# A change to a kernel

A Trainium2 kernel in raw Bass. Each change is traced through the code before it is run; then its result is given, and at the end why.

## The inputs

From the reference program:

~~~python
D_MODEL = 1024
BATCH = 1
SEQ = 512
DEPTH = 2
DEC_BATCH = 1
DEC_SEQ = 32
PAST_LEN = 256
CHUNK = 64
Q_BLOCK = 128
N_MEM = 256
MEM_HEADS = 4
MEM_HEAD = D_MODEL // MEM_HEADS
MEM_SCALE = MEM_HEAD ** -0.5
RG_WIDTH = D_MODEL // 4
RG_BLOCKS = 4
RG_BLOCK = RG_WIDTH // RG_BLOCKS
CONV_W = 4
LRU_C = 8.0
RW_HEADS = 4
RW_HEAD = 64
RW_WIDTH = RW_HEADS * RW_HEAD
RW_DECAY_LORA = 32
RW_A_LORA = 32
RW_G_LORA = 64
RW_IN = 3 * RW_WIDTH + RW_DECAY_LORA + RW_A_LORA + RW_G_LORA
RW_SPLITS = [RW_WIDTH, 2 * RW_WIDTH, 3 * RW_WIDTH, 3 * RW_WIDTH + RW_DECAY_LORA,
             3 * RW_WIDTH + RW_DECAY_LORA + RW_A_LORA]
GN_EPS = 64e-5
L2_EPS = 1e-12
MLA_HEADS = 8
QK_NOPE = 64
QK_ROPE = 32
V_HEAD = 64
Q_LORA = 256
KV_LORA = 128
MLA_IN = Q_LORA + KV_LORA + QK_ROPE
MLA_WIDTH = MLA_HEADS * V_HEAD
MLA_SCALE = (QK_NOPE + QK_ROPE) ** -0.5
ROPE_BASE = 10000.0
MIX_IN = 2 * RG_WIDTH + RW_IN + MLA_IN
MIX_SPLITS = [RG_WIDTH, 2 * RG_WIDTH, 2 * RG_WIDTH + RW_IN]
EPS = 1e-6
~~~

The reference program's inputs, by name, type and shape:

~~~text
x_prompt: float32 [1, 512, 1024]
x_sample: float32 [1, 32, 1024]
state_rg_conv: float32 [2, 1, 3, 256]
state_rg_h: float32 [2, 1, 256]
state_rw_shift: float32 [2, 1, 896]
state_rw_wkv: float32 [2, 1, 4, 64, 64]
cache_mla_ckv: float32 [2, 1, 256, 128]
cache_mla_krope: float32 [2, 1, 256, 32]
cache_mem_k: float32 [2, 1, 256, 4, 256]
cache_mem_v: float32 [2, 1, 256, 4, 256]
mem_prompt: float32 [1, 256, 1024]
norm_mix: float32 [2, 1024]
w_in: float32 [2, 1024, 1824]
rg_conv_w: float32 [2, 4, 256]
rg_conv_b: float32 [2, 256]
rg_wa: float32 [2, 4, 64, 64]
rg_ba: float32 [2, 256]
rg_wx: float32 [2, 4, 64, 64]
rg_bx: float32 [2, 256]
rg_lambda: float32 [2, 256]
rw_mu: float32 [2, 896]
rw_w0: float32 [2, 256]
rw_w2: float32 [2, 32, 256]
rw_a0: float32 [2, 256]
rw_a2: float32 [2, 32, 256]
rw_g2: float32 [2, 64, 256]
rw_k_k: float32 [2, 256]
rw_k_a: float32 [2, 256]
rw_r_k: float32 [2, 4, 64]
rw_gn_w: float32 [2, 256]
rw_gn_b: float32 [2, 256]
mla_q_norm: float32 [2, 256]
mla_kv_norm: float32 [2, 128]
mla_w_uq: float32 [2, 256, 8, 96]
mla_w_uk: float32 [2, 128, 8, 64]
mla_w_uv: float32 [2, 128, 8, 64]
w_out: float32 [2, 1024, 1024]
norm_mem: float32 [2, 1024]
norm_mem_kv: float32 [2, 1024]
mem_w_q: float32 [2, 1024, 4, 256]
mem_w_k: float32 [2, 1024, 4, 256]
mem_w_v: float32 [2, 1024, 4, 256]
mem_w_o: float32 [2, 4, 256, 1024]
norm_ffn: float32 [2, 1024]
ffn_w1: float32 [2, 1024, 4096]
ffn_w2: float32 [2, 4096, 1024]
norm_final: float32 [1024]
~~~

## The kernel

This version passes the check below. Parts that the changes do not touch are left out, as marked.

~~~python
import numpy as np
import concourse.bass as bass
from concourse import mybir
from contextlib import ExitStack
DEPTH, SEQ, DEC, PAST, D = 2, 512, 32, 256, 1024
T = SEQ + DEC
HALF = T // 2
KT = D // 128
MEM, MHEADS = 256, 4
RG_COLS, CONV = 2, 4
RGW = (CONV - 1) + SEQ + (CONV - 1) + DEC
XCW = RGW - (CONV - 1)
XH = XCW // 2 + 1
RWT = 7
RWW = 1 + SEQ + 1 + DEC
CH = 64
GRP = 128
NG = SEQ // GRP + 1
FR = SEQ + CH
NCH = FR // CH
HEADS, NOPE, ROPE = 8, 64, 32
# ... lines 22 to 24 left out
KEYS = T + PAST
# ... lines 26 to 43 left out
for _name, _w in (("wa", 256), ("wx", 256), ("low", 256), ("uq", 2 * HEADS * 128),
                  ("uk", HEADS * NOPE), ("uv", HEADS * 64), ("ckv", PAST), ("kr", PAST), ("S0", 128)):
# ... lines 46 to 50 left out
for _name, _w in (("ident", 128), ("ones", 128), ("bones", 128), ("mask2", 256), ("lev", 7 * CH),
                  ("id64", CH), ("cos", T), ("sin", T), ("reset", FR), ("maskk", SEQ), ("g_final", 8)):
# ... lines 53 to 55 left out
IN = ["x6", "g0", "g1", "x2", "x3", "x0", "x1", "gate0", "gate1", "cq0", "cq1", "ckv", "x4", "x5", "kr"]
# ... lines 57 to 78 left out
UNITS = [(h, b) for h in range(HEADS) for b in range(5)]
NORM_PARTS = [(0, 2 * GRP), (2 * GRP, T)]
NORM_UNITS = (34, 35, 36)
OUT_ROWS = (0, 1, 4, 5, 6, 7, 2, 3)
PIECES = [(0, T // 2), (T // 2, T), (0, SEQ), (SEQ, KEYS)]
# ... lines 84 to 91 stand in the diff
USES += [("w", len(UNITS) - 2), ("w", len(UNITS) - 1)]
MUNITS = [(h, b) for h in range(MHEADS) for b in range(5)]
MEM_STEPS = [("", 0)] * 18
for _u, (_h, _b) in enumerate(MUNITS):
    MEM_STEPS += [("score", _u), ("turn", _u - 1) if _u else ("", 0),
                  ("weigh", 4 * (_h - 1) + _b) if _h and _b < 4 else ("", 0)] + [("", 0)] * (_b == 4)
# ... lines 98 to 102 left out
def levels_of(g):
    return LEVELS if g < NG - 1 else DEC.bit_length() - 1
# ... lines 105 to 107 left out
def _rec_steps():
    lanes = []
    for groups in LANES:
# ... lines 111 to 116 left out
        lanes.append(lane)
# ... lines 118 to 120 left out
    for pair in zip(*lanes):
        slots += pair
# ... lines 123 to 125 left out
ATT_STEPS = 2 + 2 * len(UNITS) + 1
# ... lines 127 to 137 left out
PER_LAYER = {
# ... lines 139 to 145 left out
    "tok_T": NG, "tok_out": NG, "score_l": NG, "score_l_out": NG, "score_m": NG, "score_m_out": NG,
    "cross": CROSSES, "cross_out": CROSSES, "merge": CROSSES + NG, "merge_out": CROSSES + NG,
    "mv": NG, "mv_out": NG, "solve": NG, "solve_out": NG, "blocks": NG, "blocks_out": NG,
    "state_mm": NCH, "state_out": NCH, "y_out": NCH,
    "gn_sum": 4, "gn_mean": 2, "gn_sq": 2, "gn_var": 1, "gn_ln": 1, "gn_rstd": 2, "g_out": 2, "gn_gated": 2, "rw_y": 2,
# ... lines 151 to 158 stand in the diff
def build(nc, wall, lw_d, vec_d, cst_d, x_d, mem_d, mks_d, mvs_d, outs):
    F32, F32R = mybir.dt.float32, mybir.dt.float32r
    ALU = mybir.AluOpType
    ACT = mybir.ActivationFunctionType
    AX = mybir.AxisListType.X
    ctx = ExitStack()
    with ctx:
        base = nc.sbuf_base + -nc.sbuf_base % 32
        def place(name, col, shape, dtype):
            return nc.alloc_sbuf_tensor_at(name, shape, dtype, offset=base + 4 * col)
        def sem(name):
            return ctx.enter_context(nc.semaphore(name))
        ARENA = 53216
        col = {}
        def carve(at, limit, **shapes):
            got = []
            for name, shape in shapes.items():
                col[name] = at
                got.append(place(name, at, (128,) + shape, F32)[(slice(None),) * (len(shape) + 1)])
                at += int(np.prod(shape))
                at += -at % 8
            assert at - 7 <= limit, (at, limit)
            col["end"] = at
            return got
        xT, hT, ring, lw, vec, derv, cst, rs, stat, last_rows, mrs = carve(
            0, ARENA, xT=(8, T), hT=(8, T), ring=(RING, 8, 128), lw=(NLW,), vec=(DEPTH, NV), derv=(DEPTH, 12),
            cst=(NCST,), rs=(T,), stat=(64,), last_rows=(30,), mrs=(MEM,))
        FIX = col["end"]
        hL = place("hL", col["hT"], [128, 8, T], F32R)
# ... lines 188 to 190 left out
        MIX = FIX + 8 * T + 2 * SPLIT * 1024
        xs, kk, cq, ckv, kr, rg, gate, raw, ell, bneg, aq, ak, aP, aPT = carve(
            MIX, ARENA, xs=(RWT, FR), kk=(2, FR), cq=(2, T), ckv=(T,), kr=(T,), rg=(2, RGW), gate=(2, T),
            raw=(RWT, RWW), ell=(2, FR), bneg=(2, FR), aq=(2, T), ak=(2, KEYS), aP=(2, 512), aPT=(2, 512))
        ringR = place("ringR", col["ring"], [128, RING, 1024], F32R)
        lwL = place("lwL", col["lw"], [128, NLW], F32R)
        cqL = place("cqL", col["cq"], [128, 2, T], F32R)
        aqH = place("aqH", col["aq"], [128, 2, T], F32R)
# ... lines 199 to 204 stand in the diff
                                    et=(T,))
        gx, lat_sq, lat_r, e2 = carve(col["aq"], ARENA - 1096, gx=(2, T), lat_sq=(3, T), lat_r=(2, T), e2=(2, T))
        xc, = carve(ARENA - 1096, ARENA, xc=(2, XCW))
        rh = rgo = xc[:, :, 0:T]
        afr, bf, kf, be, ke = carve(FIX, MIX, afr=(2, 2, FR), bf=(2, FR), kf=(2, FR), be=(2, FR), ke=(2, FR))
        Lc, le = kf, ke
        one = dict(LG=(4, 128), MG=(4, 128), XX=(2, 4, CH), P=(4, CH))
        ctx0 = carve(col["end"], MIX, **one, TK=(3, 256), BK=(2, 256))
        S, = carve(col["end"], MIX, S=(3, 2, CH))
        ctx1 = carve(col["ell"], col["aq"], **{n + "1": v for n, v in one.items()})
        rstd_early, = carve(col["end"], col["aq"], rstd_early=(2, 2 * GRP))
        ctx1 += carve(col["rg"], col["gate"] + 64, TK1=(3, 256), decay=(NCH, 2))
        ctx1 += carve(col["kk"], col["cq"], BK1=(2, 256))
        decay = ctx1.pop(5)
        LG, MG, XX, P, TK, BK = ([a, b] for a, b in zip(ctx0, ctx1))
        yrw = hT[:, 2:4, :]
        mem32, = carve(MIX, ARENA, mem32=(8, MEM))
        msq, = carve(col["kk"], col["cq"], msq=(2, MEM))
        memL = place("memL", MIX, [128, 8, MEM], F32R)
        memH = place("memH", MIX + 8 * MEM, [128, 8, MEM], F32R)
        oT, mq, mks, mvs, mkp, mvp, mP, mPT, sq = carve(
            MIX, ARENA, oT=(8, T), mq=(8, T), mks=(8, MEM), mvs=(2, D), mkp=(8, MEM), mvp=(2, D), mP=(3, 256),
            mPT=(2, 2, T), sq=(2, T))
        hid, = carve(MIX, col["sq"], hid=(2, 8, T))
# ... lines 229 to 231 left out
        def C(name, a, b, rows=slice(0, 128)):
            return cst[rows, CST[name] + a:CST[name] + b]
        def V(l, name, i=0):
            return vec[:, l, VEC[name] + i:VEC[name] + i + 1]
        def W(name, a, b, rows=slice(0, 128)):
            return lw[rows, LW[name] + a:LW[name] + b]
        def bc(ap, n):
            return ap.unsqueeze(1).to_broadcast([ap.shape[0], n, ap.shape[-1]])
        def plain(ap):
            return ap.bitcast(F32)
        def pair(ap, n=2):
            return ap.rearrange("p (a b) -> p a b", a=n)
        ident, ones, bones = (C(n, 0, 128) for n in ("ident", "ones", "bones"))
        rows_of = [slice(0, 64), slice(64, 128)]
        rope, swap, chunk_rows = slice(64, 96), slice(96, 128), slice(QKD, MKD)
# ... lines 247 to 251 left out
        def bank(i, a=0, b=512):
            return PS[:, i * 512 + a:i * 512 + b]
# ... lines 254 to 264 left out
        vstep, astep, setup_abs, setup_exp, setup_vec = (
            sem(n) for n in ("vstep", "astep", "setup_abs", "setup_exp", "setup_vec"))
        s = {n: sem(n) for n in PER_LAYER}
        before = dict(sq_ready=8, sq_added=7, rms_sum=1, rms_rstd=1)
        def at(l, name, i=1):
            return before.get(name, 0) + l * PER_LAYER[name] + i
        def tile_no(l, st, i=0):
            return l * NT + TILE[(st, i)]
        def wait_tile(e, l, st, i):
            e.wait_ge(pe_done, tile_no(l, st, i) + 1)
        def wait_evac(e, l, st, i):
            eng, v = evac_value(l, TILE[(st, i)])
            e.wait_ge(evac[eng], v)
# ... lines 278 to 283 stand in the diff
            same = [u for u in USES[:USES.index(use)] if bank_of(u) == bank_of(use)]
            if not same:
                return
            kind, n = same[-1]
            if kind == "v":
                e.wait_ge(s["v_out"], at(l, "v_out", n + 1))
# ... lines 290 to 296 stand in the diff
            elif n % 4 < 2:
# ... lines 298 to 303 stand in the diff
            for program in (recurrence, attention):
                for _ in program:
                    pass
        def weighed(n):
            return bank(5, 0, n)
        def crossed(x, a=0, b=256):
            return bank(7, 256 * x + a, 256 * x + b)
        def two_banks(x, a, b, rows=slice(0, 128)):
            return PS[rows, 1024 * x:1024 * x + 1024].rearrange("p (h n) -> p h n", h=2)[:, :, a:b]
# ... lines 313 to 316 left out
        def uqH(l, h):
            return pair(ringR[:, slot_of_out(l, h % 2), T:T + 256])
        def uq(w, h):
            return w[:, LW["uq"]:LW["uq"] + 2 * HEADS * 128].rearrange("p (k h n) -> p k h n", k=2, h=HEADS)[:, :, h, :]
        def akL(l, j):
            return akL1[:, :] if j else ringR[:, slot_of_out(l, 2), 0:KEYS]
        def norm_sums(l, i, gate=False):
            if i == 0:
                return pair(bank(5))
            return two_banks((tile_no(l, "out") + (not gate)) % 2, 0, NORM_PARTS[1][1] - NORM_PARTS[1][0])
# ... lines 327 to 332 left out
        def live(g):
            return slice(0, 64 * len(chunks_of(g)))
        def far(g):
            return slice(0, 128) if len(chunks_of(g)) == 2 else rows_of[1]
        def frames(g, c):
            return slice(GRP * g + CH * c, GRP * g + CH * c + CH)
# ... lines 339 to 348 left out
        def _(e):
            def load(n):
# ... lines 351 to 353 left out
                if st == "out" and i < 2:
                    e.wait_ge(s["q_mm"], at(l, "q_mm", 2 * HEADS))
                elif st == "out" and i == 2:
                    e.wait_ge(s["a_score"], at(l, "a_score", 5 * (HEADS - 1)))
# ... lines 358 to 367 left out
            for k in range(8):
                e.wait_ge(y_ready, k + 1)
                e.dma_start(outs["y_out"][:, k, :], hT[:, k, :]).then_inc(stored["y"], 16)
            e.wait_ge(stored["y"], 16 * 8)
        @block.gpsimd
        def _(e):
# ... lines 374 to 383 left out
            for l in range(DEPTH):
# ... lines 385 to 392 left out
                e.tensor_copy(pair(last_rows[:, 26:30]), rh[:, :, SEQ - 1:T:DEC]).then_inc(s["rows_kept"], 1)
# ... lines 394 to 418 left out
                e.wait_ge(s["a_score"], at(l, "a_score", len(UNITS)))
# ... lines 420 to 442 left out
        def _(e):
            def mm(out, a, b, start=True, stop=True):
                return e.matmul(out, lhsT=a, rhs=b, start=start, stop=stop)
# ... lines 446 to 456 left out
            def beside_in(l, i):
                if i == 0:
                    rms(3 * l)
                elif i in (2, 3):
# ... lines 461 to 467 left out
                    rows = slice(32 * m, 32 * m + 32)
# ... lines 469 to 499 left out
            def dense_steps(l, st, group=None, h_from=0):
                for i in range(*((0, {"in": N_IN}.get(st, 8)) if group is None else (8 * group, 8 * group + 8))):
# ... lines 502 to 541 left out
                    if (st, i) == ("out", 1) and l == 0:
                        e.wait_ge(msq_added, 7)
                        mm(bank(6, 0, MEM), ones, msq[:, 0, :]).then_inc(mem_sum, 1)
# ... lines 545 to 549 left out
            for l in range(DEPTH):
# ... lines 551 to 667 left out
                def state(g, c):
# ... lines 669 to 674 left out
                    for t in range(2):
                        for h in range(2):
                            r = rows_of[h]
# ... lines 678 to 700 left out
                def norm_sum(i):
# ... lines 702 to 705 left out
                    for t in range(2):
                        last = mm(norm_sums(l, i)[:, t, :], bones, yrw[:, t, a:b])
                    last.then_inc(s["gn_sum"], 1)
                def norm_squares(i):
# ... lines 710 to 712 left out
                    for t in range(2):
                        last = mm(norm_sums(l, i)[:, t, :], bones, norm_rstd(i)[:, t, :])
                    last.then_inc(s["gn_sum"], 1)
                def norm_gate(i):
# ... lines 717 to 719 left out
                    for t in range(2):
                        last = mm(norm_sums(l, i, True)[:, t, :], W("low", 128 * t, 128 * t + 128, rows_of[1]),
                                  xs[64:128, 6, a:b])
# ... lines 723 to 725 left out
                def project(n):
                    h, p = n // 4, n % 4
                    wait_bank(e, l, ("p", n))
                    o = bank(bank_of(("p", n)))
                    a, b = PIECES[p]
                    if p < 2:
                        e.wait_ge(s["uq_lo"], at(l, "uq_lo", h + 1))
                        for k in range(2):
                            last = three(mm, o[:, 0:b - a], [uqH(l, h)[:, k, :], uq(lwL, h)[:, k, :]],
# ... lines 735 to 744 stand in the diff
                    if u == 0:
                        e.wait_ge(s["marks"], at(l, "marks"))
                    if b == 0:
                        e.wait_ge(s["q_out"], at(l, "q_out", 2 * h + 2))
                        e.wait_ge(s["k_out"], at(l, "k_out", 2 * h + 2))
                    wait_bank(e, l, ("s", u))
                    j = h % 2
                    if b < 4:
                        o, q, keys, rows = bank(bank_of(("s", u)), 0, 128 * b + 128), slice(128 * b, 128 * b + 128), \
                            slice(0, 128 * b + 128), slice(0, MKD)
                    else:
                        o, q, keys, rows = bank(bank_of(("s", u)), 0, KEYS - SEQ)[0:DEC, :], slice(SEQ, T), \
                            slice(SEQ, KEYS), slice(0, QKD)
                    mm(o, aqH[rows, j, q], akH[rows, j, keys], True, False)
                    mm(o, aqH[0:QKD, j, q], akL(l, j)[0:QKD, keys], False, False)
                    mm(o, aqL[0:QKD, j, q], akH[0:QKD, j, keys], False, True).then_inc(s["a_score"], 1)
                def turn(u):
                    h, b = UNITS[u]
                    e.wait_ge(s["a_norm"], at(l, "a_norm", u + 1))
                    if u:
                        e.wait_ge(s["a_T_out"], at(l, "a_T_out", u))
# ... lines 766 to 769 left out
                    else:
                        e.transpose(bank(6, 0, DEC)[0:DEC, :], aP[0:DEC, u % 2, 0:DEC], ident[0:DEC, 0:DEC])
                        for j in range(2):
                            last = e.transpose(bank(6, 128 * j + 128, 128 * j + 128 + DEC),
                                               aP[0:DEC, u % 2, DEC + 128 * j:DEC + 128 * j + 128],
                                               ident[0:DEC, 0:DEC])
                    last.then_inc(s["a_T"], 1)
                def weigh(u):
# ... lines 778 to 795 stand in the diff
                    for p in range(2):
                        project(p)
# ... lines 798 to 807 stand in the diff
                        if u:
                            turn(u - 1)
                        yield
                    turn(len(UNITS) - 1)
                    weigh(len(UNITS) - 2)
                    yield
                    weigh(len(UNITS) - 1)
                e.wait_ge(s["ckv_n"], at(l, "ckv_n"))
                e.wait_ge(s["bonus"], at(l, "bonus", 2))
                for kind, n in USES[:FIRST - 2]:
# ... lines 818 to 820 left out
                    src = ckv[:, 128 * n:128 * n + (128 if n < 4 else DEC)] if n < 5 else \
                        W("ckv", 128 * (n - 5), 128 * (n - 4))
                    wait_bank(e, l, ("v", n))
                    mm(bank(bank_of(("v", n)))[0:src.shape[-1], :], src, W("uv", 0, 512)).then_inc(s["v_mm"], 1)
# ... lines 825 to 833 left out
                def attention_mem():
                    for kind, n in MEM_STEPS:
                        if kind == "score":
# ... lines 837 to 844 left out
                            m = 128 if b < 4 else DEC
                            keys = mkp if b < 4 else mks
                            for j in range(2):
                                last = mm(bank(4 + u % 2, 0, MEM)[0:m, :], mq[:, 2 * h + j, 128 * b:128 * b + m],
                                          keys[:, 2 * h + j, :], j == 0, j == 1)
                            last.then_inc(s["m_score"], 1)
                        elif kind == "turn":
                            u, m = n, 128 if MUNITS[n][1] < 4 else DEC
# ... lines 853 to 859 left out
                        elif kind == "weigh":
                            h, i = n // 4, n % 4 // 2
                            va, a, b = ((mvp, 0, SEQ), (mvs, SEQ, T))[n % 2]
# ... lines 863 to 865 left out
                            for j in range(2):
                                last = mm(bank(7, 0, b - a), va[:, j, 256 * h + 128 * i:256 * h + 128 * i + 128],
# ... lines 868 to 879 left out
        def _(e):
            steps = 0
            def act(out, in_, f, **kw):
                return e.activation(out, in_, f, **kw)
# ... lines 884 to 888 left out
            def split(n):
# ... lines 890 to 892 left out
                act(wH[:, n % SPLIT], ring[:, n % RING], ACT.Copy).then_inc(w_hi, 1)
# ... lines 894 to 907 left out
            def scaled_hi(l, gain, k):
                act(hH[:, k, :], xT[:, k, :], ACT.Copy, scale=V(l, gain, k)).then_inc(s["h_hi"], 1)
            def mixed_hi(src, k):
                act(hH[:, k, :], src[:, k, :], ACT.Copy).then_inc(s["h_hi"], 1)
# ... lines 912 to 920 left out
            for l in range(DEPTH):
                def uq_hi(h):
# ... lines 923 to 927 left out
                    act(uqH(l, h), uq(lw, h), ACT.Copy).then_inc(s["uq_hi"], 1)
                for i in range(N_IN):
# ... lines 930 to 934 left out
                    elif i == 2:
                        e.wait_ge(s["low_ready"], at(l, "low_ready"))
                        act(xs[0:32, 6, 0:T], xs[0:32, 6, 0:T], ACT.Tanh)
                        act(xs[64:128, 6, 0:T], xs[64:128, 6, 0:T], ACT.Tanh, scale=0.5).then_inc(s["low_tanh"], 1)
# ... lines 939 to 950 left out
                    elif i == 6:
                        e.wait_ge(s["kk_raw"], at(l, "kk_raw"))
                        act(e1, kk[:, :, 0:T], ACT.Square).then_inc(s["kk_sq"], 1)
# ... lines 954 to 980 left out
                    elif i == 12:
                        wait_evac(e, l, "in", IN.index("ckv"))
                        act(lat_sq[:, 0:2, :], cq, ACT.Square)
                        act(lat_sq[:, 2, :], ckv, ACT.Square).then_inc(s["lat_sq"], 1)
                    elif i == 13:
# ... lines 986 to 990 left out
                        for k in range(2):
                            act(cqH(l, k), cq[:, k, :], ACT.Copy).then_inc(s["cq_hi"], 1)
# ... lines 993 to 1000 left out
                def tokens_out(g):
                    x, r = lane_of(g), live(g)
                    e.wait_ge(s["tok_T"], at(l, "tok_T", nth("tokens", g)))
                    act(TK[x][r, 0:2, :], pair(bank(2 * x))[r], ACT.Copy)
                    act(BK[x][r], pair(bank(2 * x + 1))[r], ACT.Copy).then_inc(s["tok_out"], 1)
                def merged_out(g, b):
                    x, r = lane_of(g), live(g)
                    e.wait_ge(s["merge"], at(l, "merge", nth("merge", g, b)))
                    if b < levels_of(g) - 1:
                        act(XX[x].rearrange("p a b n -> p a (b n)"), two_banks(x, 0, 256), ACT.Copy)\
                            .then_inc(s["merge_out"], 1)
                    else:
                        for c in chunks_of(g):
                            last = act(XX[x][rows_of[c], 1, :, :], pair(bank(2 * x + 1, 0, 256), 4)[rows_of[1 - c]],
                                       ACT.Copy)
                        last.then_inc(s["merge_out"], 1)
                        e.wait_ge(s["mv"], at(l, "mv", nth("solve", g)))
                        act(TK[x][r, 2, :], bank(2 * x, 256, 512)[r, :], ACT.Copy).then_inc(s["mv_out"], 1)
                def solved_out(g):
                    x, r = lane_of(g), live(g)
                    e.wait_ge(s["solve"], at(l, "solve", nth("solve", g)))
                    act(TK[x][r, 1:3, :], pair(bank(2 * x))[r], ACT.Copy).then_inc(s["solve_out"], 1)
# ... lines 1023 to 1029 left out
                            merged_out(g, b)
                        elif kind == "solve":
                            solved_out(g)
                        yield
                def norm_early(i):
                    if i == 1:
                        e.wait_ge(s["gn_mean"], at(l, "gn_mean", 1))
                        act(rstd_early, yrw[:, :, slice(*NORM_PARTS[0])], ACT.Square).then_inc(s["gn_sq"], 1)
                    elif i == 2:
                        link(act(rstd_early, rstd_early, ACT.Ln, scale=1.0 / 64, bias=K(C_GN)))
                        act(rstd_early, rstd_early, ACT.Exp, scale=-0.5).then_inc(s["gn_rstd"], 1)
                def sums_kept():
                    e.wait_ge(s["gn_sum"], at(l, "gn_sum", 2))
                    act(rstd_early, norm_sums(l, 0), ACT.Copy).then_inc(s["gn_var"], 1)
                def group_norm():
                    e.wait_ge(s["y_out"], at(l, "y_out", NCH))
                    split(tile_no(l, "out", 0))
                    mixed_hi(rgo, OUT_ROWS[0])
                    e.wait_ge(s["gn_mean"], at(l, "gn_mean", 2))
                    act(norm_rstd(1), yrw[:, :, slice(*NORM_PARTS[1])], ACT.Square).then_inc(s["gn_sq"], 1)
                    mixed_hi(rgo, OUT_ROWS[1])
                    mixed_hi(hT, OUT_ROWS[2])
# ... lines 1052 to 1055 left out
                    for k in OUT_ROWS[3:6]:
                        mixed_hi(hT, k)
                    split(tile_no(l, "out", 1))
                    e.wait_ge(s["rw_y"], at(l, "rw_y", 2))
                    for k in OUT_ROWS[6:]:
                        mixed_hi(hT, k)
                def queries_hi(n):
                    h, p = n // 4, n % 4
                    e.wait_ge(s["q_sum"], at(l, "q_sum", 2 * h + p + 1))
                    a, b = PIECES[p]
                    act(aqH[0:QKD, h % 2, a:b], hT[0:QKD, h % 2, a:b], ACT.Copy).then_inc(s["q_hi"], 1)
                def keys_hi(n):
# ... lines 1068 to 1101 stand in the diff
                            bias=stat[0:n, 18 + u % 2:19 + u % 2],
                            accum_out=stat[0:n, 20 + u % 2:21 + u % 2]).then_inc(s["a_exp"], 1)
                        if u == NORM_UNITS[0] + 1:
                            norm_early(1)
                        yield
                        if u == NORM_UNITS[2]:
                            norm_early(2)
                        if h + 1 < HEADS and b in (1, 2):
                            queries_hi(4 * (h + 1) + b - 1)
                        if h + 1 < HEADS and b in (2, 3):
# ... lines 1112 to 1114 left out
                        if h + 2 < HEADS and b == 3:
# ... lines 1116 to 1119 left out
                    turned_out(len(UNITS) - 1)
                    head_out(len(UNITS) - 2)
                    yield
                    head_out(len(UNITS) - 1)
                e.wait_ge(s["rows_kept"], at(l, "rows_kept", 2))
                for kind, j in USES[:FIRST - 2]:
# ... lines 1126 to 1130 left out
                    n = DEC if j == 4 else 128
                    e.wait_ge(s["v_mm"], at(l, "v_mm", j + 1))
                    act(values(j)[0:n, :], bank(bank_of(("v", j)))[0:n, :], ACT.Copy).then_inc(s["v_out"], 1)
# ... lines 1134 to 1136 left out
                for i in range(8):
# ... lines 1138 to 1148 left out
                    if i == 5:
                        e.wait_ge(s["mem_scaled"], at(l, "mem_scaled"))
                        act(memH[:, :, :], mem32, ACT.Copy).then_inc(s["mem_hi"], 1)
                    wait_evac(e, l, "out", i)
                    square(3 * l + 1, i)
                for st in ("mk", "mv"):
                    for i in range(8):
# ... lines 1156 to 1165 left out
                        if st == "mk":
                            act(mkp[:, i, :], bank(2 * (tile_no(l, st, i) % 2), 0, 256),
                                ACT.Copy).then_inc(evac["act"], 1)
                        else:
                            o = values_bank(l, i) * 512
                            act(mvp[:, :, 128 * i - 128:128 * i + 128], pair(PS[:, o:o + 1024])[:, :, 0:256],
                                ACT.Copy).then_inc(evac["act"], 1)
# ... lines 1173 to 1178 left out
                def attention_mem():
                    for kind, n in MEM_STEPS:
# ... lines 1181 to 1186 left out
                        elif kind == "turn":
# ... lines 1188 to 1190 left out
                            act(mPT[:, h % 2, :, 128 * b:128 * b + m], pair(bank(6, 0, 256))[:, :, 0:m],
                                ACT.Copy).then_inc(s["m_T_out"], 1)
                        elif kind == "weigh":
                            a, b = ((0, SEQ), (SEQ, T))[n % 2]
                            e.wait_ge(s["m_pv"], at(l, "m_pv", n + 1))
                            act(oT[:, n // 2, a:b], bank(7, 0, b - a), ACT.Copy).then_inc(s["m_o"], 1)
# ... lines 1197 to 1230 left out
        def _(e):
# ... lines 1232 to 1238 left out
            def split(n):
                e.wait_ge(w_hi, n + 1)
                tt(wL[:, n % SPLIT], ring[:, n % RING], plain(wH[:, n % SPLIT]), ALU.subtract).then_inc(w_lo, 1)
# ... lines 1242 to 1249 left out
            def mixed_lo(l, h_from, src, k, j):
                e.wait_ge(s["h_hi"], at(l, "h_hi", h_from + j + 1))
                tt(hL[:, k, :], src[:, k, :], plain(hH[:, k, :]), ALU.subtract).then_inc(s["h_ready"], 1)
# ... lines 1253 to 1286 left out
            for l in range(DEPTH):
# ... lines 1288 to 1293 left out
                def uq_lo(h):
                    e.wait_ge(s["uq_hi"], at(l, "uq_hi", h + 1))
                    tt(uq(lwL, h), uq(lw, h), plain(uqH(l, h)), ALU.subtract).then_inc(s["uq_lo"], 1)
                for i, name in enumerate(IN):
# ... lines 1298 to 1309 left out
                    if name[0] == "x":
                        tt(raw[:, t, 1:1 + SEQ], ps[:, 0:SEQ], rs[:, 0:SEQ], ALU.mult)
                        tt(raw[:, t, 2 + SEQ:RWW], ps[:, SEQ:T], rs[:, SEQ:T], ALU.mult).then_inc(evac["dve"], 1)
# ... lines 1313 to 1326 left out
                    elif name[:2] == "cq":
                        tt(cq[:, t, :], ps, rs, ALU.mult).then_inc(evac["dve"], 1)
                    elif name == "ckv":
                        tt(ckv, ps, rs, ALU.mult).then_inc(evac["dve"], 1)
# ... lines 1331 to 1336 left out
                    elif name[0:2] == "ga":
                        tt(gate[:, t, :], ps, rs, ALU.mult).then_inc(evac["dve"], 1)
                    else:
                        tt(rg[:, t, 3:3 + SEQ], ps[:, 0:SEQ], rs[:, 0:SEQ], ALU.mult)
                        tt(rg[:, t, 6 + SEQ:RGW], ps[:, SEQ:T], rs[:, SEQ:T], ALU.mult).then_inc(evac["dve"], 1)
# ... lines 1342 to 1361 left out
                    elif i == 7:
                        e.wait_ge(s["rg_ln"], at(l, "rg_ln"))
                        tt(ru, ru, xc, ALU.subtract).then_inc(s["rg_q"], 1)
# ... lines 1365 to 1382 left out
                    elif i == 10:
                        link(ts(gx, gx, 0.044715, 1.0, ALU.mult, ALU.add))
                        tt(gx, gx, gate, ALU.mult).then_inc(s["rg_gelu_in"], 1)
                    elif i == 11:
# ... lines 1387 to 1389 left out
                        stt(rgo, gate, 0.5, rh, ALU.mult, ALU.mult).then_inc(s["rg_done"], 1)
                    elif i == 12:
# ... lines 1392 to 1396 left out
                        stt(ckv, ckv, V(l, "kv_norm"), lat_r[:, 1, :], ALU.mult, ALU.mult).then_inc(s["ckv_n"], 1)
# ... lines 1398 to 1400 left out
                    elif i == 13:
                        e.wait_ge(s["rows_kept"], at(l, "rows_kept", 2))
                        for t in range(2):
                            e.wait_ge(s["rk_sum"], at(l, "rk_sum", t + 1))
                            tt(bonus[:, t, :], Q(2 + t), xs[:, 4 + t, 0:T], ALU.mult).then_inc(s["bonus"], 1)
                e.wait_ge(s["frames_zeroed"], at(l, "frames_zeroed"))
                def decay_sums(i):
# ... lines 1408 to 1416 left out
                    tt(by_chunk(le), by_chunk(Lc), end, ALU.subtract).then_inc(s["decay_cum"], 1)
                def factors(i):
# ... lines 1419 to 1426 left out
                    tt(afr[:, 1, :, :], xs[:, 0:2, :], afr[:, 1, :, :], ALU.mult).then_inc(s["factors"], 1)
# ... lines 1428 to 1461 left out
                def states_out(g, c):
# ... lines 1463 to 1465 left out
                    e.tensor_copy(S[:, 2 if n == NCH - 1 else (n + 1) % 2, :, :], pair(bank(2 * x + c, 128, 256))).then_inc(s["state_out"], 1)
# ... lines 1467 to 1486 left out
                def norm_mean(i):
                    y = yrw[:, :, slice(*NORM_PARTS[i])]
                    e.wait_ge(s["gn_sum"], at(l, "gn_sum", 2 * i + 1))
                    stt(y, norm_sums(l, i), -1.0 / 64, y, ALU.mult, ALU.add).then_inc(s["gn_mean"], 1)
                def norm_gated(i):
                    cols = slice(*NORM_PARTS[i])
# ... lines 1493 to 1500 left out
                def norm_end(i):
                    y = yrw[:, :, slice(*NORM_PARTS[i])]
                    e.wait_ge(s["gn_rstd"], at(l, "gn_rstd", i + 1))
                    link(tt(y, y, norm_rstd(i), ALU.mult))
                    tt(y, y, bonus[:, :, slice(*NORM_PARTS[i])], ALU.add).then_inc(s["rw_y"], 1)
                def group_norm():
# ... lines 1507 to 1509 left out
                    for j in range(8):
# ... lines 1511 to 1517 left out
                        mixed_lo(l, 8, hT if k >= 2 else rgo, k, j)
                def queries_out(n):
                    h, p = n // 4, n % 4
                    if h >= 2:
                        e.wait_ge(s["a_score"], at(l, "a_score", 5 * (h - 1)))
# ... lines 1523 to 1525 left out
                    q, ps = hT[:, h % 2, a:b], bank(bank_of(("p", n)), 0, b - a)
                    tt(q[0:QKD, :], ps[0:QKD, :], C("cos", a, b, slice(0, QKD)), ALU.mult)
# ... lines 1528 to 1530 left out
                def queries_lo(n):
# ... lines 1532 to 1534 left out
                    tt(aqL[0:QKD, h % 2, a:b], hT[0:QKD, h % 2, a:b], plain(aqH[0:QKD, h % 2, a:b]),
                       ALU.subtract).then_inc(s["q_out"], 1)
                def rotary_keys_lo(j):
                    tt(akL(l, j)[rope, 0:T], kr[rope, :], plain(akH[rope, j, 0:T]), ALU.subtract)
                    tt(akL(l, j)[rope, T:KEYS], W("kr", 0, PAST, rope), plain(akH[rope, j, T:KEYS]), ALU.subtract)
                def keys_lo(n):
# ... lines 1541 to 1548 stand in the diff
                    ts(stat[0:n, 18 + u % 2:19 + u % 2], stat[0:n, 16 + u % 2:17 + u % 2], -scale, None,
                       ALU.mult).then_inc(s[name + "_max"], 1)
                def normalise(u, name, p, n, nk):
                    e.wait_ge(s[name + "_exp"], at(l, name + "_exp", u + 1))
                    r = stat[0:n, 22 + u % 2:23 + u % 2]
                    link(e.reciprocal(r, stat[0:n, 20 + u % 2:21 + u % 2]))
                    m = p[0:n, u % 2, 0:nk]
                    ts(m, m, r, None, ALU.mult).then_inc(s[name + "_norm"], 1)
                def size(b):
                    return (128, 128 * b + 128) if b < 4 else (DEC, KEYS - SEQ)
                def attention():
                    for j in range(2):
                        e.tensor_copy(akH[rope, j, 0:T], kr[rope, :])
                        ins = e.tensor_copy(akH[rope, j, T:KEYS], W("kr", 0, PAST, rope))
# ... lines 1563 to 1571 left out
                    for u, (h, b) in enumerate(UNITS):
                        if u == 0:
                            queries_lo(1)
                        maximum(u, "a", *size(b), MLA_SCALE, bank_of(("s", u)))
# ... lines 1576 to 1583 left out
                        if h + 1 < HEADS and b < 2:
                            queries_out(n + b)
                        if h + 1 < HEADS and b in (2, 3):
                            queries_lo(n + b - 2)
                        if h + 2 < HEADS and b == 4:
# ... lines 1589 to 1592 left out
                        if h + 1 < HEADS and b in (2, 3):
# ... lines 1594 to 1598 left out
                for i in range(8):
# ... lines 1600 to 1606 left out
                    if i == 6:
                        e.wait_ge(s["mem_hi"], at(l, "mem_hi"))
                        tt(memL[:, :, :], mem32, plain(memH[:, :, :]), ALU.subtract).then_inc(s["memn"], 1)
# ... lines 1610 to 1672 left out
            for k in range(8):
                stt(hT[:, k, :], xT[:, k, :], C("g_final", k, k + 1), rs, ALU.mult, ALU.mult).then_inc(y_ready, 1)
# ... lines 1675 to 1679 left out
def _constants(norm_final):
    f = np.float32
    c = np.zeros((128, NCST), f)
    def put(name, a, rows=slice(0, 128)):
        c[rows, CST[name]:CST[name] + a.shape[1]] = a
    i = np.arange(128)
    row, col = i[:, None], i[None, :]
# ... lines 1687 to 1712 left out
def kernel(**inputs):
# ... lines 1714 to 1718 left out
    def rows(m):
# ... lines 1720 to 1727 left out
    def put(name, at, m, r=slice(0, 128)):
# ... lines 1729 to 1787 left out
    last = o["last_out"]
# ... lines 1789 to 1795 left out
    ckv = o["ckv_out"].transpose(0, 2, 1)[:, None]
# ... lines 1797 to 1802 left out
~~~

## The check

Each version is built for the chip and then run in the instruction-level simulator with its race detector on. The run must end, and the outputs must be finite and agree with the reference within bounds. A version can fail by a data race, a semaphore race, a deadlock, NaN or inf, wrong values, a read of memory that it has not written, or a refusal by the build. The simulator fills memory that was never written with NaN and refuses most reads of bytes that still belong to an earlier tile.

## Change 1, to the kernel above

~~~diff
--- before.py
+++ after.py
@@ -84,8 +84,10 @@
 USES = [("v", j) for j in range(7)] + [("p", p) for p in (2, 3, 0, 1)]
 FIRST = len(USES)
 for _u, (_h, _b) in enumerate(UNITS):
-    USES += [("s", _u)] + [("w", _u - 2)] * (_u > 1)
-    if _h + 1 < HEADS and _b < 4:
+    USES.append(("s", _u))
+    if _u > 1 and UNITS[_u - 2][0] % 2:
+        USES.append(("w", _u - 2))
+    if _h + 1 < HEADS and _b < (2 if _h % 2 == 0 else 4):
         USES.append(("p", 4 * (_h + 1) + _b))
     if _u in NORM_UNITS:
         USES.append(("g", NORM_UNITS.index(_u)))
@@ -151,8 +153,8 @@
     "lat_sq": 1, "lat_sum": 1, "lat_rstd": 1, "cq_n": 1, "ckv_n": 1, "kr_ready": 1,
     "cq_hi": 2, "cq_lo": 1, "uq_hi": HEADS, "uq_lo": HEADS, "marks": 1,
     "v_mm": 7, "v_out": 7, "q_mm": 2 * HEADS, "q_read": 2 * HEADS, "q_sum": 2 * HEADS, "q_hi": 2 * HEADS,
-    "q_out": 2 * HEADS, "k_mm": 2 * HEADS, "k_hi": 2 * HEADS, "k_out": 2 * HEADS,
-    "a_score": 40, "a_max": 40, "a_exp": 40, "a_norm": 40, "a_T": 40, "a_T_out": 40, "a_pv": 40, "a_o": 40,
+    "q_out": 2 * HEADS, "k_mm": HEADS, "k_kept": HEADS, "k_hi": 2 * HEADS, "k_out": 2 * HEADS,
+    "a_score": 40, "a_max": 40, "a_exp": 40, "a_norm": 40, "a_T": 40, "a_T_out": 40, "a_pv": 20, "a_o": 20,
     "m_score": 20, "m_max": 20, "m_exp": 20, "m_norm": 20, "m_T": 20, "m_T_out": 20, "m_pv": 16, "m_o": 16,
     "mem_scaled": 1, "mem_hi": 1, "memn": 1, "hid_sq": 32, "hid_hi": 32, "hid_lo": 32,
 }
@@ -199,6 +201,10 @@
         aqL = place("aqL", col["hT"], [128, 2, T], F32R)
         akH = place("akH", col["ak"], [128, 2, KEYS], F32R)
         akL1 = place("akL1", col["xs"], [128, KEYS], F32R)
+        aPTf, = carve(col["aPT"], ARENA, aPTf=(1024,))
+        odd_turned, = carve(col["kk"] + 512, col["cq"], odd_turned=(384,))
+        k_prompt, = carve(col["xs"] + 2 * FR, col["kk"], k_prompt=(SEQ,))
+        k_others, = carve(col["rg"] + 792, col["gate"] + 64, k_others=(KEYS - SEQ,))
         av, = carve(col["raw"] - 1024, col["ell"] - 2 * T, av=(7, 512))
         bonus, = carve(col["ell"] - 2 * T, col["ell"], bonus=(2, T))
         ra, rix, ru, e1, et = carve(col["aq"], ARENA - 1096, ra=(2, XCW), rix=(2, XCW), ru=(2, XCW), e1=(2, T),
@@ -278,6 +284,22 @@
         def bank_of(use):
             i = USES.index(use)
             return 4 + (i % 2 if i < FIRST else use[0] != "s")
+        def turned(u):
+            h, b = UNITS[u]
+            n = 128 * b + 128 if b < 4 else 3 * DEC
+            if h % 2:
+                return W("wa", 0, n) if b % 2 else odd_turned[:, 0:n]
+            if b == 3:
+                return W("uv", 0, n)
+            at_ = (0, 128, 384, 0, 768)[b]
+            return aPTf[:, at_:at_ + n]
+        def keys_kept(h, p):
+            if p == 3:
+                return k_others[0:64, :]
+            return W("wa", 0, SEQ, rows_of[0]) if h < 2 else k_prompt[0:64, :]
+        def weighed_no(u):
+            h, b = UNITS[u]
+            return 5 * (h // 2) + b + 1
         def values(j):
             return av[:, (j + 2) % 7, :]
         def wait_bank(e, l, use):
@@ -290,7 +312,7 @@
             elif kind == "s":
                 e.wait_ge(s["a_exp"], at(l, "a_exp", n + 1))
             elif kind == "w":
-                e.wait_ge(s["a_o"], at(l, "a_o", n + 1))
+                e.wait_ge(s["a_o"], at(l, "a_o", weighed_no(n)))
             elif kind == "g":
                 name = ("gn_mean", "gn_var", "gn_gated")[n]
                 e.wait_ge(s[name], at(l, name))
@@ -298,6 +320,7 @@
                 e.wait_ge(s["q_read"], at(l, "q_read", 2 * (n // 4) + n % 4 + 1))
             else:
                 e.wait_ge(s["k_out"], at(l, "k_out", 2 * (n // 4) + n % 4 - 1))
+                e.wait_ge(s["k_kept"], at(l, "k_kept", n // 4 + n % 4 - 1))
         def weave(recurrence, attention):
             for turn in TURNS:
                 next(recurrence if turn == "r" else attention, None)
@@ -735,10 +758,10 @@
                                          [cqH(l, k)[:, a:b], cqL[:, k, a:b]], k == 0, k == 1)
                         last.then_inc(s["q_mm"], 1)
                     elif p == 2:
-                        mm(o[0:64, :], W("uk", 64 * h, 64 * h + 64), ckv[:, 0:SEQ]).then_inc(s["k_mm"], 1)
+                        mm(o, W("uk", 64 * h, 64 * h + 128), ckv[:, 0:SEQ]).then_inc(s["k_mm"], 1)
                     else:
-                        mm(o[0:64, 0:DEC], W("uk", 64 * h, 64 * h + 64), ckv[:, SEQ:T])
-                        mm(o[0:64, DEC:DEC + PAST], W("uk", 64 * h, 64 * h + 64),
+                        mm(o[:, 0:DEC], W("uk", 64 * h, 64 * h + 128), ckv[:, SEQ:T])
+                        mm(o[:, DEC:DEC + PAST], W("uk", 64 * h, 64 * h + 128),
                            W("ckv", 0, PAST)).then_inc(s["k_mm"], 1)
                 def score(u):
                     h, b = UNITS[u]
@@ -778,18 +801,18 @@
                     h, b = UNITS[u]
                     e.wait_ge(s["a_T_out"], at(l, "a_T_out", u + 1))
                     wait_bank(e, l, ("w", u))
-                    rows = rows_of[h % 2]
+                    heads = ((h - 1, turned(u - 5)), (h, turned(u)))
                     if b < 4:
-                        o = weighed(128)[rows, :]
                         for j in range(b + 1):
-                            last = mm(o, values(j)[:, 64 * h:64 * h + 64], aPT[:, u % 2, 128 * j:128 * j + 128],
-                                      j == 0, j == b)
+                            for i, m in heads:
+                                last = mm(weighed(128)[rows_of[i % 2], :], values(j)[:, 64 * i:64 * i + 64],
+                                          m[:, 128 * j:128 * j + 128], j == 0, j == b)
                     else:
-                        o = weighed(DEC)[rows, :]
-                        mm(o, values(4)[0:DEC, 64 * h:64 * h + 64], aPT[0:DEC, u % 2, 0:DEC], True, False)
-                        for j in range(2):
-                            last = mm(o, values(5 + j)[:, 64 * h:64 * h + 64],
-                                      aPT[:, u % 2, 128 * j + 128:128 * j + 128 + DEC], False, j == 1)
+                        for j in range(3):
+                            for i, m in heads:
+                                r = slice(0, 128) if j else slice(0, DEC)
+                                last = mm(weighed(DEC)[rows_of[i % 2], :], values(4 + j)[r, 64 * i:64 * i + 64],
+                                          m[r, DEC * j:DEC * j + DEC], j == 0, j == 2)
                     last.then_inc(s["a_pv"], 1)
                 def attention():
                     e.wait_ge(s["cq_lo"], at(l, "cq_lo"))
@@ -798,10 +821,10 @@
                         yield
                     for u, (h, b) in enumerate(UNITS):
                         score(u)
-                        if u >= 2:
+                        if u >= 2 and UNITS[u - 2][0] % 2:
                             weigh(u - 2)
                         yield
-                        if h + 1 < HEADS and b < 4:
+                        if h + 1 < HEADS and b < (2 if h % 2 == 0 else 4):
                             project(4 * (h + 1) + b)
                         if u in NORM_UNITS:
                             norm_early(NORM_UNITS.index(u))
@@ -1068,34 +1091,37 @@
                     h, p = n // 4, n % 4
                     if h >= 2:
                         e.wait_ge(s["a_score"], at(l, "a_score", 5 * (h - 1)))
-                    e.wait_ge(s["k_mm"], at(l, "k_mm", 2 * h + p - 1))
                     a, b = PIECES[p]
-                    act(akH[0:64, h % 2, a:b], bank(bank_of(("p", n)), 0, b - a)[0:64, :],
-                        ACT.Copy).then_inc(s["k_hi"], 1)
+                    if h % 2:
+                        act(akH[0:64, 1, a:b], keys_kept(h - 1, p), ACT.Copy).then_inc(s["k_hi"], 1)
+                        return
+                    e.wait_ge(s["k_mm"], at(l, "k_mm", h + p - 1))
+                    o = bank(bank_of(("p", n)), 0, b - a)
+                    act(akH[0:64, 0, a:b], o[0:64, :], ACT.Copy).then_inc(s["k_hi"], 1)
+                    if h:
+                        e.wait_ge(s["k_out"], at(l, "k_out", 2 * h))
+                    act(keys_kept(h, p), o[64:128, :], ACT.Copy).then_inc(s["k_kept"], 1)
                 def turned_out(u):
                     h, b = UNITS[u]
                     e.wait_ge(s["a_T"], at(l, "a_T", u + 1))
                     if b < 4:
-                        last = act(aPT[:, u % 2, 0:128 * b + 128], bank(6, 0, 128 * b + 128), ACT.Copy)
+                        last = act(turned(u), bank(6, 0, 128 * b + 128), ACT.Copy)
                     else:
-                        act(aPT[0:DEC, u % 2, 0:DEC], bank(6, 0, DEC)[0:DEC, :], ACT.Copy)
-                        last = act(pair(aPT[:, u % 2, 128:384])[:, :, 0:DEC],
-                                   pair(bank(6, 128, 384))[:, :, 0:DEC], ACT.Copy)
+                        act(turned(u)[0:DEC, 0:DEC], bank(6, 0, DEC)[0:DEC, :], ACT.Copy)
+                        last = act(pair(turned(u)[:, DEC:3 * DEC]), pair(bank(6, 128, 384))[:, :, 0:DEC], ACT.Copy)
                     last.then_inc(s["a_T_out"], 1)
                 def head_out(u):
                     h, b = UNITS[u]
                     n = 128 if b < 4 else DEC
-                    e.wait_ge(s["a_pv"], at(l, "a_pv", u + 1))
-                    rows = rows_of[h % 2]
-                    act(hT[rows, 4 + h // 2, 128 * b:128 * b + n], weighed(n)[rows, :],
-                        ACT.Copy).then_inc(s["a_o"], 1)
+                    e.wait_ge(s["a_pv"], at(l, "a_pv", weighed_no(u)))
+                    act(hT[:, 4 + h // 2, 128 * b:128 * b + n], weighed(n), ACT.Copy).then_inc(s["a_o"], 1)
                 def attention():
                     for p in range(2):
                         queries_hi(p)
                         yield
                     for u, (h, b) in enumerate(UNITS):
                         n, nk = (128, 128 * b + 128) if b < 4 else (DEC, KEYS - SEQ)
-                        if u >= 2:
+                        if u >= 2 and UNITS[u - 2][0] % 2:
                             head_out(u - 2)
                         e.wait_ge(s["a_max"], at(l, "a_max", u + 1))
                         act(aP[0:n, u % 2, 0:nk], bank(bank_of(("s", u)), 0, nk)[0:n, :], ACT.Exp, scale=MLA_SCALE,
@@ -1541,8 +1567,13 @@
                     h, p = n // 4, n % 4
                     e.wait_ge(s["k_hi"], at(l, "k_hi", 2 * h + p - 1))
                     a, b = PIECES[p]
-                    tt(akL(l, h % 2)[0:64, a:b], bank(bank_of(("p", n)), 0, b - a)[0:64, :],
-                       plain(akH[0:64, h % 2, a:b]), ALU.subtract).then_inc(s["k_out"], 1)
+                    if h % 2:
+                        e.wait_ge(s["k_kept"], at(l, "k_kept", h - 1 + p - 1))
+                        whole = keys_kept(h - 1, p)
+                    else:
+                        whole = bank(bank_of(("p", n)), 0, b - a)[0:64, :]
+                    tt(akL(l, h % 2)[0:64, a:b], whole, plain(akH[0:64, h % 2, a:b]),
+                       ALU.subtract).then_inc(s["k_out"], 1)
                 def maximum(u, name, n, nk, scale, scores):
                     e.wait_ge(s[name + "_score"], at(l, name + "_score", u + 1))
                     link(e.reduce_max(stat[0:n, 16 + u % 2:17 + u % 2], bank(scores, 0, nk)[0:n, :], AX))
~~~

### Trace

1. Hunks in the diff's order.
- `USES`: "w" entries only for units of odd heads; an odd next head gets only p=0,1.
- `PER_LAYER`: `k_mm` 8, new `k_kept` 8, `a_pv` and `a_o` 20.
- Placements: `aPTf`, `odd_turned`, `k_prompt`, `k_others`.
- Helpers: `turned`, `keys_kept`, `weighed_no`; `wait_bank` follows.
- PE: `project` makes keys for two heads, `weigh` does two heads, the loop conditions follow.
- ACT: `keys_hi`, `turned_out`, `head_out`. DVE: `keys_lo`.

2. Does the program order still match `USES`? PE issues score(u), then weigh(u-2) if `UNITS[u - 2][0] % 2`, then the project under `b < (2 if h % 2 == 0 else 4)`, then the norm. `USES` appends s, w, p, g under the same tests. u=0: s0, p4. u=2: s2 only. u=5 (h=1,b=0): s5, p8. u=7: s7, w5, p10. u=39: s39, w37; then w38, w39. The first eleven entries are unchanged, so the special banks hold. It matches.

3. Semaphore totals. `k_mm`: even heads 0,2,4,6, two each, 8. ACT waits `h + p - 1`: h=0 gives 1,2; h=2 gives 3,4; h=6 gives 7,8. `k_kept` has the same numbering. `k_hi` and `k_out` still advance for all heads, 16. Weighs: 4 odd heads × 5 = 20; `weighed_no`: u=5 gives 5*0+0+1=1, u=9 gives 5, u=15 (h=3) gives 6, u=39 gives 20. All agree with `at`.

4. Do the new places fit? FR=576, so kk is 1152 columns; `odd_turned` covers 512..896, above `BK1` (512 columns) and `msq` (512). `rg` is 2*550=1100, padded to 1104; `TK1` takes 768 and `decay` 18 padded to 24, ending at 792, where `k_others` starts; 792+288=1080. `k_prompt` is 512 of the 576 of xs tile 2, while `akL1` covers xs 0..800 and tile 2 starts at 1152. `aPTf` is the 1024 columns of `aPT`. `carve` rewrites `col["end"]`, but the `afr` carve sets it again before `ctx0` reads it. No overlap among live names follows.

5. Turned shapes. Even head: b=0 at 0..128, b=1 at 128..384, b=2 at 384..768, b=4 at 768..864, b=3 in `uv`, which is 512 wide. Odd: b=1 uses 256 and b=3 uses 512 of `wa` followed by `wx` (256+256); b=0,2,4 use `odd_turned`, at most 384. For b=4 the writes are [0:32,0:32] and two blocks at 32..96; `weigh` reads `m[r, DEC * j:DEC * j + DEC]` with r=0:32 for j=0. Every byte read was written.

6. Is a turned buffer rewritten before its weigh? `odd_turned` is written for u=5, 7, 9. PE issues weigh(5) after score(7), and turn(7) in the trip u=8. ACT writes u=7 after `a_T` 8. The Trainium skill's TensorE page says matmuls start and complete in program order, so weigh(5) has finished. `wa`: u=6 is read by weigh(6) after score(8); turned_out(8) waits `a_T` 9, later. Even slots: turned(0) is rewritten at u=10, weigh(5) precedes; turned(3) in `uv` is rewritten at u=13, weigh(8) at trip 10 precedes; turned(4) is rewritten at u=14, weigh(9) at trip 11 precedes. Closed.

7. Is `uv` or `wa` still needed within the layer? All seven v matmuls are issued before scores, and turned_out(3) waits on a later transpose. `wa` rows 0:64 hold head 1's prompt keys until keys_hi(6) and keys_lo(6). The first turned write there is u=6, behind score(6), and score(5) waited `k_out` 4. Closed.

8. Key keeping. Head 2's p=2 is kept at `k_prompt` during u=7, after `k_out` 4, which score(5) already demanded, so there is no cycle. `keys_kept(2,3)` reuses `k_others`; that same wait covers keys_lo(7). Head 3's keys_hi reads bytes ACT itself wrote without a local wait for `k_kept`. PE's next use of bank 5 waits `k_kept` (weigh(7) after p=11), then `a_pv` reaches ACT's head_out(7), before keys_hi(14). For head 0, p0 and p1 reuse banks 5 and 4 and wait `k_kept` 1 and 2, then q_mm leads through DVE to ACT. Ordered.

9. PSUM sharing. ACT reads rows 64:128 of the key bank while DVE may read rows 0:64. The Trainium skill's PSUM page reports different quadrants of a bank as clean when measured. `wait_bank` waits both `k_out` and `k_kept` before rewriting. In `weigh`, two groups interleave in bank 5 on rows 0:64 and 64:128; start clears only the written quadrants' bits, so neither loses its sum. In p=3 the second start clears bits, not the first piece's data.

10. Operands. `W("uk", 64h, 64h+128)` at h=6 ends at 512, the width. The output has 128 rows. Columns 64..127 are the next head's keys, landing on rows 64:128. ACT moves rows 64:128 to 0:64, a form `merged_out` already uses. `head_out` copies 128 rows into `hT[:, 4 + h // 2]`, even head low, odd head high, as before.

11. The end of the layer. weigh(38) and weigh(39) follow score(39), so reads of `wa`, `uv`, `odd_turned` and `aPTf` run after `a_score` 40. GpSimd has `e.wait_ge(s["a_score"], at(l, "a_score", len(UNITS)))`; what it then touches is left out. If the memory lands at MIX, `mem32` is 2048 columns, inside xs, clear of these; `msq` ends at kk+512, exactly where `odd_turned` starts. If the next layer's `lw` load hung on that wait, weigh(38) would race it; those lines are left out and nothing printed shows it.

12. Last readers of xs tile 2 before head 2's keys: `factors` builds `afr` and the frames before the recurrence, while printed later reads use xs 6. The recurrence's token reads are left out, so that is not shown as a conflict.

13. Counts, banks, buffer lifetimes and key passing all close on printed lines. The riskiest new access is weigh(38) reading `W("wa")` and `W("uv")` after the last score. Within the layer it is closed by `a_T_out` waits and PE order; the reload of `lw` remains the residual risk, as a data race. The forecast is a pass.

Verdict before the run: it passes the check (chance of passing: 69 in 100).

### Result

The version failed with a data race.

~~~text
RaceCondition: Single-core race (core 0)
READ(rstd_early_117) without proper synchronization with prior op WRITE(rstd_early_117) which is Activation instruction #265, but this READ is only synchronized with Activation instructions through #262.
Prior Instruction I-16937 : ACT Activation wait:S[gn_sum]>=2 out=[dt.float32@rstd_early_117_set:[[512, 128], [1, 512]]] in=[dt.float32@PS_set+2560:[[4096, 128], [1, 512]], 0, 1, 0] func=ActivationFunctionType.Copy  update:S[gn_var]++1
Current Instruction I-16944 : ACT Activation out=[dt.float32@rstd_early_117_set:[[512, 128], [1, 512]]] in=[dt.float32@rstd_early_117_set:[[512, 128], [1, 512]], dt.float32@stat_57_set+62:[[64, 128], [1, 1]], 0.015625, 0] func=ActivationFunctionType.Ln  update:S[astep]++1
~~~

## Trying a fix

The message names the `ACT.Copy` of `sums_kept` as activation #265, the unsynchronised write of `rstd_early`. The `ACT.Ln` of `norm_early(2)` reads it while synchronised only through #262. `sums_kept` increments `gn_var`, but ACT never waits for it. Before the change, the "g" use of unit 35 made PE wait for `gn_var` before weigh(34), and ACT waited for that weigh's `a_pv` in `head_out(34)`, ahead of the `Ln`. Unit 34 is head 6, an even head, so the new `UNITS[u - 2][0] % 2` tests in `USES`, in PE's loop and in ACT's loop drop that detour; the next weigh is weigh(35), in trip 37. The repair has to order the `Ln` after the copy. A wait for `gn_var` directly before the `Ln` does it without bringing back a weigh. The other printed steps of the `rstd_early` chain have waits: `gn_mean`, `gn_sum`, `link` and `gn_rstd`.

~~~diff
--- before.py
+++ after.py
@@ -1060,4 +1060,5 @@
                         act(rstd_early, yrw[:, :, slice(*NORM_PARTS[0])], ACT.Square).then_inc(s["gn_sq"], 1)
                     elif i == 2:
+                        e.wait_ge(s["gn_var"], at(l, "gn_var"))
                         link(act(rstd_early, rstd_early, ACT.Ln, scale=1.0 / 64, bias=K(C_GN)))
                         act(rstd_early, rstd_early, ACT.Exp, scale=-0.5).then_inc(s["gn_rstd"], 1)
~~~

`gn_var` rises once per layer, on the very copy the `Ln` needs, and the message shows that copy earlier on ACT, so `at(l, "gn_var")` is reachable and cannot deadlock. No count or place changes. What remains is a second fault behind this one: left-out waits at the end of the layer that still rest on the old `a_pv` or `a_o` chain, or the reload of `lw` against weigh(38). A pass is more likely than not. Chance of passing: 73 in 100.

The patched version passed the check.

The run confirms that the one wait removes the reported race and that no second fault lay behind it in the check; the patched version was not run on a chip. It is a real completion wait, so it cures the fault and gives up nothing of the change, only the freedom of the `Ln` to start before the copy completes. "ACT never waits for it" can be read off printed lines only.

## Why change 1 failed

ACT needs a wait that reaches its own earlier write; queue order does not count. This comes from the message. Before the change a detour through PE and back to ACT supplied it. After the change the "g" use of unit 36 follows the "g" use of unit 35 on its bank, so a `wait_bank` for it would make PE wait for the copy; the waits of `norm_gate` are left out. By the message, nothing carries such a wait back to ACT before the Ln.

Harm on a chip is unclear. The Trainium skill's VectorE page calls a same-engine read-after-write unsafe and measured a stale ScalarE accumulator output used as `scale`. For two DVE ops the same page reports that one intervening op removed the staleness. Here the Exp of unit 36 likely stands between the copy and the Ln, but the call of `sums_kept` is in left-out lines.

The trace in hindsight. No step visited `norm_early` or `sums_kept` on ACT. Step 2 worked out u=0, 2, 5, 7 and 39 and asked only whether PE's order matches `USES`; the norm units 34 to 36, where a removed weigh meets "g" entries, were passed over. No step listed the waits lost with the removed `weigh(u - 2)` and `head_out(u - 2)`. Taking u=36 would have shown the loss.

Step 8 traced this very kind of indirect path, through `a_pv` and `head_out(7)`, for the kept keys, and its count holds; the same question was never put to `rstd_early`. Step 13's claim that everything closes was therefore too wide. Its leading risk, a reload of `lw`, is not what the run reported, and the patched version passed with those lines unchanged.

To carry over. When a change makes a call conditional, list for each skipped trip the waits it carried on every engine, and check whether unrelated code on that engine, such as a same-engine read-after-write, relied on them.
